# A change to a kernel

A Trainium2 kernel in raw Bass. Each change is traced through the code before it is run; then its result is given, and at the end why.

## The inputs

From the reference program:

~~~python
D_MODEL = 1024
BATCH = 1
SEQ = 2048
DEPTH = 1
C_CONV = 512
CONV_WIDTH = 31
N_HEADS = 8
HEAD_DIM = 64
H_IDX = 8
D_IDX = 64
TOPK_MAX = 256
Q_BLOCK = 128
D_FF = 2816
N_BRANCH = 2
RMS_EPS = 1e-6
LN_EPS = 1e-5
IN_SIZES = (2 * C_CONV, N_HEADS * HEAD_DIM, HEAD_DIM, HEAD_DIM, H_IDX * D_IDX, D_IDX, H_IDX, N_BRANCH * D_MODEL)
N_IN = 2 * C_CONV + N_HEADS * HEAD_DIM + 2 * HEAD_DIM + H_IDX * D_IDX + D_IDX + H_IDX + N_BRANCH * D_MODEL
kernel_name = "hybrid_conformer_conv_dsa_gated_block"
_drawn_inputs = setup_inputs
def setup_inputs(seed: int = 0) -> dict:
    key = jax.random.key(seed)
    ks = jax.random.split(key, 20)
    f32 = jnp.float32
    def nrm(k, shape, fan_in):
        return jax.random.normal(k, shape, f32) * (fan_in ** -0.5)
    def gain(k, shape):
        return 1.0 + 0.02 * jax.random.normal(k, shape, f32)
    return {
        "x": jax.random.normal(ks[0], (BATCH, SEQ, D_MODEL), f32),
        "norm_mix": gain(ks[1], (DEPTH, D_MODEL)),
        "w_in": nrm(ks[2], (DEPTH, D_MODEL, N_IN), D_MODEL),
        "b_gate": 0.02 * jax.random.normal(ks[3], (DEPTH, N_BRANCH * D_MODEL), f32),
        "conv_w": nrm(ks[4], (DEPTH, CONV_WIDTH, C_CONV), CONV_WIDTH),
        "conv_b": 0.02 * jax.random.normal(ks[5], (DEPTH, C_CONV), f32),
        "conv_ln_g": gain(ks[6], (DEPTH, C_CONV)),
        "conv_ln_b": 0.02 * jax.random.normal(ks[7], (DEPTH, C_CONV), f32),
        "w_conv_out": nrm(ks[8], (DEPTH, C_CONV, D_MODEL), C_CONV),
        "w_attn_out": nrm(ks[9], (DEPTH, N_HEADS * HEAD_DIM, D_MODEL), N_HEADS * HEAD_DIM),
        "w_out": nrm(ks[10], (DEPTH, D_MODEL, D_MODEL), D_MODEL),
        "norm_ffn": gain(ks[11], (DEPTH, D_MODEL)),
        "w_ffn_gate": nrm(ks[12], (DEPTH, D_MODEL, D_FF), D_MODEL),
        "w_ffn_up": nrm(ks[13], (DEPTH, D_MODEL, D_FF), D_MODEL),
        "w_ffn_down": nrm(ks[14], (DEPTH, D_FF, D_MODEL), D_FF),
        "norm_final": gain(ks[15], (D_MODEL,)),
    }
def setup_inputs(seed=0):
    import zlib
    import numpy as np
    out = dict(_drawn_inputs(seed))
    spreads = {}
    factors = {'b_gate': 8.0,
     'conv_b': 4.221,
     'conv_ln_g': 6.853,
     'conv_ln_b': 8.0,
     'norm_ffn': 4.074,
     'norm_final': 2.862}
    for name, (base, spread) in spreads.items():
        noise = np.random.default_rng([zlib.crc32(name.encode()), seed]).standard_normal(out[name].shape)
        drawn = base * np.exp(spread * noise) if base else spread * noise
        out[name] = __import__('jax').numpy.asarray(drawn.astype(out[name].dtype))
    for name, factor in factors.items():
        out[name] = (out[name] * factor).astype(out[name].dtype)
    return out
~~~

## The kernel

This version passes the check below. Parts that the changes do not touch are left out, as marked.

~~~python
import concourse.bass as bass
from concourse import mybir
from concourse.bass import ds
from contextlib import ExitStack
def build_block(nc, A):
    f32, f32r = mybir.dt.float32, mybir.dt.float32r
    ALU, ACT, AX = mybir.AluOpType, mybir.ActivationFunctionType, mybir.AxisListType
    P = 128
    SEQ, D = A["x"].shape[1], A["x"].shape[2]
    CC = A["conv_b"].shape[1]
    TAPS = A["conv_w"].shape[1]
    DFF = A["w_ffn_gate"].shape[2]
    HEADS, DH, TOPK = 8, 64, 256
    RMS_EPS, LN_EPS = 1e-6, 1e-5
    ROWS = 512
    GROUPS = SEQ // ROWS
    RT = ROWS // P
    KD = D // P
    KC = CC // P
    NF = DFF // P
    PARTS = [8, 8, 6]
    assert sum(PARTS) == NF
    ROUNDS = TOPK // 8
    MARK = -3.0e38
    MASKED = -3.0e37
    BIG = 1.0e30
    COL_A, COL_GT = 0, CC
    COL_Q = 2 * CC
    COL_KV = COL_Q + HEADS * DH
    COL_QI = COL_KV + 2 * DH
    COL_KIWI = COL_QI + HEADS * DH
    COL_GA = COL_KIWI + DH + HEADS
    COL_GB = COL_GA + D
    N_CONV, N_Q, N_GATE, N_CO = 2 * KC, 2 * HEADS * DH // P, KD, KC
    A_CONV, A_Q = 0, N_CONV
    A_KV = A_Q + N_Q
    A_KIWI = A_KV + 1
    A_GB = A_KIWI + 1
    A_GA = A_GB + N_GATE
    A_CO = A_GA + N_GATE
    LEN = {"A": A_CO + N_CO, "C": HEADS * DH // P + KD, "F": 3 * NF}
    ORDER = [("A", 0), ("C", 0)]
# ... lines 43 to 45 left out
    BASE, TOTAL = {}, 0
    for ph in ORDER:
        BASE[ph] = TOTAL
        TOTAL += LEN[ph[0]]
        assert LEN[ph[0]] % 2 == 0
    def blocks(g):
        return range(RT * g, RT * g + RT)
    def picks(b):
        return (b + 1) * P > TOPK
    def units(b):
        n = (b + 1) * P
        return [(s, min(512, n - s)) for s in range(0, n, 512)]
    IDX_UNITS = [sum(HEADS * len(units(b)) for b in blocks(g) if picks(b)) for g in range(GROUPS)]
    PICKED = [sum(picks(b) for b in blocks(g)) for g in range(GROUPS)]
# ... lines 60 to 68 left out
    gb_dram = nc.dram_tensor("gate_b_scratch", (GROUPS, P, KD, ROWS), f32, kind="Internal").ap()
    ma_dram = nc.dram_tensor("conv_branch_scratch", (GROUPS, P, KD, ROWS), f32, kind="Internal").ap()
    x1_dram = nc.dram_tensor("x1_scratch", (GROUPS, P, RT, D), f32, kind="Internal").ap()
    qs_dram = nc.dram_tensor("q_scratch", (GROUPS, P, HEADS, ROWS), f32, kind="Internal").ap()
    ctx = ExitStack()
    with ctx:
        def sb(name, shape, dt):
            return ctx.enter_context(nc.sbuf_tensor(name, shape, dt))
        def region(first, second):
            with nc.sbuf_tensor(*first) as a:
                pass
            return a, sb(*second)
        def sem(name):
            return ctx.enter_context(nc.semaphore(name))
        attn, HT = region(("attn", [P, 2 * KD * ROWS], f32), ("HT", [P, 2, KD, ROWS], f32r))
        GAIN = attn[:, 6 * ROWS:8 * ROWS]
        NY = attn[:, KD * ROWS:2 * KD * ROWS].rearrange("p (t d) -> p t d", t=RT)
        att = attn[:, 0:4 * ROWS].rearrange("p (j n) -> p j n", j=4)
        rsb = attn[:, 4 * ROWS:4 * ROWS + 2 * P].rearrange("p (s n) -> p s n", s=2)
        bcs = attn[:, 4 * ROWS + 2 * P:4 * ROWS + 4 * P].rearrange("p (s n) -> p s n", s=2)
        probs, HF = region(("probs", [P, 2, 2, SEQ], f32), ("HF", [P, 2, KD, ROWS], f32r))
        XR, QS = region(("XR", [P, RT, D], f32), ("QS", [P, HEADS, ROWS], f32r))
        YS, QI = region(("YS", [P, RT, D], f32), ("QI", [P, HEADS, ROWS], f32r))
        M = QI[:, :, :].rearrange("p (m a) n -> p m (a n)", m=2)
        ATS = QI[:, :, :].rearrange("p (m a) n -> p m a n", m=2)
        KH = sb("KH", [P, SEQ], f32r)
        KL = sb("KL", [P, SEQ], f32r)
        IH = sb("IH", [P, SEQ], f32r)
        IL = sb("IL", [P, SEQ], f32r)
        VV = sb("VV", [P, 2, SEQ // P, DH], f32r)
        WH = sb("WH", [P, 2, 1024], f32r)
        WL = sb("WL", [P, 2, 1024], f32r)
        RAW = sb("RAW", [P, 2, 1024], f32)
        TMP, PT = region(("TMP", [P, 4, 512], f32), ("PT", [P, 2, 2, 512], f32r))
        W = sb("W", [P, KC * (ROWS + TAPS - 1) + KC * ROWS + KD * ROWS], f32)
        XT = W[:, 0:RT * D].rearrange("p (t d) -> p t d", t=RT)
        XN = W[:, RT * D:(RT + 2) * D].rearrange("p (t d) -> p t d", t=2)
        W_USED = (RT + 2) * D
        GW = ROWS + TAPS - 1
        GLU = W[:, 0:KC * GW].rearrange("p (c n) -> p c n", c=KC)
        ACC = W[:, KC * GW:KC * GW + KC * ROWS].rearrange("p (c n) -> p c n", c=KC)
        SGA = W[:, KC * GW + KC * ROWS:].rearrange("p (c n) -> p c n", c=KD)
        SC = W[:, 0:RT * SEQ].rearrange("p (t n) -> p t n", t=RT)
        GB = W[:, 0:KD * ROWS].rearrange("p (c n) -> p c n", c=KD)
        MA = W[:, KD * ROWS:2 * KD * ROWS].rearrange("p (c n) -> p c n", c=KD)
        HIST = sb("HIST", [P, KC, TAPS - 1], f32)
        ident = sb("ident", [P, P], f32)
        identr = sb("identr", [P, P], f32r)
        meanm = sb("meanm", [P, P], f32)
        ones = sb("ones", [P, DH], f32)
        upper = sb("upper", [P, P], f32)
        dist = sb("dist", [P, 512], f32)
        vrow = W[0:44, W_USED + CC:W_USED + CC + P]
        vcol = sb("vcol", [P, 44], f32)
        cwrow = W[0:TAPS, W_USED:W_USED + CC]
        cw = sb("cw", [P, KC, 32], f32)
        wi = sb("wi", [P, RT, HEADS], f32)
        ssq = sb("ssq", [P, 4, 8], f32)
        m8 = sb("m8", [P, 8], f32)
        mx = sb("mx", [P, 2, 2], f32)
        den = sb("den", [P, 2, 2], f32)
        rs = sb("rs", [P, 2, 2], f32)
        PS = ctx.enter_context(nc.psum_tensor("PS", [P, 8, 512], f32))
        V_MIX, V_FFN, V_BG, V_CB, V_LG, V_LB = 0, 8, 16, 32, 36, 40
        w_in_slot = [sem("w_arrived0"), sem("w_arrived1")]
        w_hi, w_lo, w_used = sem("w_hi"), sem("w_lo"), sem("w_used")
        consts_in, consts_pool, vec_psum, vec_ready = sem("consts_in"), sem("consts_pool"), sem("vec_psum"), sem("vec_ready")
        identr_ready = sem("identr_ready")
        dstep, astep, gstep = sem("dve_step"), sem("act_step"), sem("pool_step")
        x_in, ssq_done, rstd_done, sqrt_done = sem("x_in"), sem("ssq_done"), sem("rstd_done"), sem("sqrt_done")
        xn_ready, xn_used, t_hi, t_ready = sem("xn_ready"), sem("xn_used"), sem("t_hi"), sem("t_ready")
        sig_done, glu_done, conv_step, conv_free = sem("sig_done"), sem("glu_done"), sem("conv_step"), sem("conv_free")
        q_hi, q_free = sem("q_hi"), sem("q_free")
        kv_copied, kv_psum, v_hi, v_ready = sem("kv_copied"), sem("kv_psum"), sem("v_hi"), sem("v_ready")
        acc_ready, mean_psum, sq_done, var_psum, ln_sqrt, ln_ready = (sem("acc_ready"), sem("mean_psum"), sem("sq_done"),
                                                                      sem("var_psum"), sem("ln_sqrt"), sem("ln_ready"))
        xc_ready, sw_done, sw_hi, sw_ready = sem("xc_ready"), sem("sw_done"), sem("sw_hi"), sem("sw_ready")
        gate_free, gb_stage, gb_out, ma_done, ma_out = sem("gate_free"), sem("gb_stage"), [sem("gb_out0"), sem("gb_out1")], sem("ma_done"), [sem("ma_out0"), sem("ma_out1")]
        qs_out, qs_in = sem("qs_out"), sem("qs_in")
        idx_psum, idx_relu, idx_sum = sem("idx_psum"), sem("idx_relu"), sem("idx_sum")
        tk_max, tk_rep = sem("topk_max"), sem("topk_replaced")
        m_ready, s_psum, max_done, exp_done = sem("mask_ready"), sem("s_psum"), sem("max_done"), sem("exp_done")
        pt_psum, pt_hi, pt_ready, pt_used = sem("pt_psum"), sem("pt_hi"), sem("pt_ready"), sem("pt_used")
        rsb_ready, pv_psum, bc_done, att_done = sem("rsb_ready"), sem("pv_psum"), sem("bc_copied"), sem("att_done")
        at_hi, at_ready = sem("at_hi"), sem("at_ready")
        gm_in, mg_sum, mg_hi, mg_ready = sem("gates_in"), sem("merged_sum"), sem("merged_hi"), sem("merged_ready")
        xr_in, wo_psum, x1_done, x1_out = sem("xr_in"), sem("wo_psum"), sem("x1_done"), sem("x1_out")
        x1_in, sg_done, up_done, h_prod, h_hi, h_ready = sem("x1_in"), sem("silu_done"), sem("up_copied"), sem("h_product"), sem("h_hi"), sem("h_ready")
        y_psum, y_copied, y_added, ny_done = sem("y_psum"), sem("y_copied"), sem("y_added"), sem("ny_done")
        gain_in, f_ssq, f_rstd, f_scaled, f_gained, y_out = sem("gain_in"), sem("f_ssq"), sem("f_rstd"), sem("f_scaled"), sem("f_gained"), sem("y_out")
        def s_bank(b, head):
            return 2 * (head % 2) if len(units(b)) <= 2 else 0
        def halves(b):
            mid = min(b + 1, 2 * ((b + 3) // 4))
            return [(0, mid), (mid, b + 1)]
        PT_END = []
        for b in range(SEQ // P):
            for j in range(HEADS // 2):
                PT_END.append((PT_END[-1] if PT_END else 0) + (b + 2) // 2)
        def att_j(j):
            return att[:, j, 0:ROWS]
        block = ctx.enter_context(nc.Block())
        @block.sync
        def _(sp):
            def load(c, slot, dst, src):
                if not isinstance(c, int) or c >= 2:
                    sp.wait_ge(w_lo, c - 1)
                sp.dma_start(dst, src).then_inc(w_in_slot[slot], 16)
            def cols(slot, k):
                return RAW[:, slot, :].rearrange("p (k n) -> p k n", k=k)
            def store_rows(g):
                for i, t in enumerate(range(RT - 1, -1, -1)):
                    sp.wait_ge(f_gained, RT * g + i + 1)
                    sp.dma_start(out_v[:, RT * g + t, :], NY[:, t, :]).then_inc(y_out, 16)
            for ph, g in ORDER:
                c0 = BASE[ph, g]
                if ph == "A":
# ... lines 186 to 188 left out
                    for col, at, n in ((COL_Q, A_Q, 4), (COL_QI, A_Q + 4, 4)):
                        with sp.Fori(0, n // 2) as i:
                            for u in range(2):
                                load(c0 + at + u + 2 * i, u, cols(u, KD), win_v[:, :, ds(col + P * u + 2 * P * i, P)])
# ... lines 193 to 232 left out
        def _(pool):
            steps = [0]
            def chained(ins):
                steps[0] += 1
                ins.then_inc(gstep, 1)
                pool.wait_ge(gstep, steps[0])
            def lo(c, slot):
                pool.wait_ge(w_hi, c + 1)
                nc.gpsimd.tensor_tensor(out=WL[:, slot, :], in0=RAW[:, slot, :], in1=WH[:, slot, :].bitcast(f32),
                                        op=ALU.subtract).then_inc(w_lo, 1)
            def lo_run(c0, n):
                with pool.Fori(0, n // 2) as i:
                    for u in range(2):
                        lo(c0 + u + 2 * i, u)
# ... lines 247 to 256 left out
            def hidden(n, base_h, up_to):
                pass
            h_done = 0
            y_done = 0
            for ph, g in ORDER:
# ... lines 262 to 265 left out
                for n in PARTS:
                    base_h = h_done
                    def product(j):
                        s = j % 2
                        pool.wait_ge(sg_done, base_h + j + 1)
                        pool.wait_ge(up_done, base_h + j + 1)
                        nc.gpsimd.tensor_tensor(out=TMP[:, s, :], in0=TMP[:, s, :], in1=TMP[:, 2 + s, :],
                                                op=ALU.mult).then_inc(h_prod, 1)
                    def h_lo(j):
                        pool.wait_ge(h_hi, base_h + j + 1)
                        nc.gpsimd.tensor_tensor(out=HT[:, 1, j, :], in0=TMP[:, j % 2, :], in1=HT[:, 0, j, :].bitcast(f32),
                                                op=ALU.subtract).then_inc(h_ready, 1)
                    def add_row(i):
                        t, half = RT - 1 - i // 2, i % 2
                        pool.wait_ge(y_copied, y_done // 2 + i // 2 + 1)
                        xr = XR[:, t, 512 * half:512 * half + 512]
                        nc.gpsimd.tensor_tensor(out=xr, in0=xr, in1=YS[:, t, 512 * half:512 * half + 512],
                                                op=ALU.add).then_inc(y_added, 1)
                    last_part = c0 + 3 * n == BASE[ph, g] + LEN["F"]
                    if c0 == BASE[ph, g]:
# ... lines 286 to 326 left out
        def _(act):
            def hi(c, slot):
                if isinstance(c, int) and c >= TOTAL:
                    return
                half = (c // 2 if isinstance(c, int) else None)
                act.wait_ge(w_in_slot[slot], hi_wait(c, slot))
                if not isinstance(c, int) or c >= 2:
                    act.wait_ge(w_used, c - 1)
                nc.scalar.activation(WH[:, slot, :], RAW[:, slot, :], ACT.Copy).then_inc(w_hi, 1)
            def hi_wait(c, slot):
                return (c - slot) * 8 + 16
            def used(c):
                act.wait_ge(w_used, c + 1)
# ... lines 340 to 346 left out
            N_CONSTS = 7
            n_step = [0]
            def row_ssq(t, src, dst, done):
                nc.scalar.activation(PS[:, 2 * t:2 * t + 2, :].rearrange("p a n -> p (a n)"), src, ACT.Square, accum_out=dst).then_inc(done, 1)
            idx_done, head_done, pt_done, pair_done, h_done, y_done = 0, 0, 0, 0, 0, 0
            norms, parts = 0, 0
# ... lines 353 to 365 left out
            def transposed_hi(dst, vec, n):
                act.wait_ge(xn_used, RT * (n + 1))
                if n == 0:
                    act.wait_ge(vec_ready, 1)
                for k in range(KD):
                    nc.scalar.activation(dst[:, 0, k, :], PS[:, k, :], ACT.Copy,
                                         scale=vcol[:, vec + k:vec + k + 1]).then_inc(t_hi, 1)
            for ph, g in ORDER:
                c0 = BASE[ph, g]
                if ph == "A":
# ... lines 376 to 412 left out
                    for j, (dst, c) in enumerate(((KH, c0 + A_KV), (IH, c0 + A_KIWI))):
# ... lines 414 to 417 left out
                        nc.scalar.activation(TMP[:, 2 + j, :], PS[:, 4 + j, :], ACT.Copy,
                                             scale=1.0 if j == 0 else HEADS ** -0.5).then_inc(kv_copied, 1)
                        hi(c + 2, c % 2)
                    for d in range(KD):
# ... lines 422 to 471 left out
                    for b in blocks(g):
                        if not picks(b):
                            continue
                        for h in range(HEADS):
                            for s, w in units(b):
                                act.wait_ge(idx_psum, idx_done + 1)
                                if idx_done >= 4:
                                    act.wait_ge(idx_sum, idx_done - 3)
                                nc.scalar.activation(TMP[:, idx_done % 4, 0:w], PS[:, idx_done % 8, 0:w], ACT.Relu,
                                                     scale=DH ** -0.5).then_inc(idx_relu, 1)
                                idx_done += 1
                elif ph == "C":
                    def evacuate(lo_t, hi_t):
                        nonlocal pt_done
                        for t2 in range(lo_t, hi_t, 2):
                            w = min(2, hi_t - t2) * 2 * P
                            s = pt_done % 2
                            act.wait_ge(pt_psum, pt_done + 1)
                            if pt_done >= 2:
                                act.wait_ge(pt_used, pt_done - 1)
                            nc.scalar.activation(PT[:, s, 0, 0:w], PS[:, 4 + s, 0:w], ACT.Copy).then_inc(pt_hi, 1)
                            pt_done += 1
                    def weigh(n):
                        s = n % 2
                        act.wait_ge(pv_psum, n + 1)
                        if n >= 2:
                            act.wait_ge(att_done, 2 * (n - 1))
                        nc.scalar.activation(bcs[:, s, :], PS[:, 6 + s, 2 * P:3 * P], ACT.Copy).then_inc(bc_done, 1)
                    pairs = [(b, j) for b in blocks(g) for j in range(HEADS // 2)]
                    for i, (b, j) in enumerate(pairs):
                        for e in range(2):
                            h = 2 * j + e
                            n = (b + 1) * P
                            act.wait_ge(max_done, head_done + 1)
                            if e == 0 and pair_done >= 2:
                                act.wait_ge(pt_psum, PT_END[pair_done - 2])
                                act.wait_ge(rsb_ready, 2 * (pair_done - 1))
                            nb = (len(units(b)))
                            bank0 = s_bank(b, head_done)
                            pr = pair_done % 2
                            nc.scalar.activation(probs[:, pr, e, 0:n],
                                                 PS[:, bank0:bank0 + nb, :].rearrange("p a n -> p (a n)")[:, 0:n], ACT.Exp,
                                                 bias=mx[:, pr, e:e + 1], scale=2.0 ** -(h + 1),
                                                 accum_out=den[:, pr, e:e + 1]).then_inc(exp_done, 1)
                            head_done += 1
                            if i > 0:
# ... lines 518 to 524 left out
                    for j in range(HEADS // 2):
                        if j == 0:
                            act.wait_ge(att_done, 2 * pair_done)
                        nc.scalar.activation(ATS[:, 0, j, :], att_j(j), ACT.Copy).then_inc(at_hi, 1)
                    act.wait_ge(m_ready, RT * (g + 1))
# ... lines 530 to 550 left out
                else:
# ... lines 552 to 556 left out
                    if g < GROUPS - 1:
                        act.wait_ge(idx_sum, sum(IDX_UNITS[:g + 2]))
                    for n in PARTS:
                        base_h = h_done
                        def h_hi_part(j):
                            act.wait_ge(h_prod, base_h + j + 1)
                            nc.scalar.activation(HT[:, 0, j, :], TMP[:, j % 2, :], ACT.Copy).then_inc(h_hi, 1)
# ... lines 564 to 583 left out
                        if last_part:
                            hi(c0 + n + 1, 1)
                        if not last_part:
                            if y_done:
                                act.wait_ge(y_added, 2 * y_done)
                            for i, t in enumerate(range(RT - 1, -1, -1)):
                                if i < RT - 1:
                                    act.wait_ge(y_psum, (RT - 1) * parts + i + 1)
                                else:
                                    used(c0 + n - 1)
                                    hi(c0 + n + 1, 1)
                                nc.scalar.activation(YS[:, t, :], PS[:, 2 * t:2 * t + 2, :].rearrange("p a n -> p (a n)"),
                                                     ACT.Copy).then_inc(y_copied, 1)
                                y_done += 1
                        parts += 1
                        c0 += n
                    for i, t in enumerate(range(RT - 1, -1, -1)):
                        act.wait_ge(ny_done, RT * g + i + 1)
                        if i == RT - 1 and g < GROUPS - 1:
                            act.dma_start(QS[:, :, :].bitcast(f32), qs_dram[g + 1]).then_inc(qs_in, 16)
                        if i:
                            act.wait_ge(f_ssq, RT * g + i)
                        nc.scalar.activation(TMP[:, 0:2, :].rearrange("p a n -> p (a n)"), NY[:, t, :], ACT.Square,
                                             accum_out=ssq[:, 3, t:t + 1]).then_inc(f_ssq, 1)
                    act.wait_ge(f_ssq, RT * (g + 1))
        @block.vector
        def _(dve):
            steps = [0]
            def chained(ins):
                steps[0] += 1
                ins.then_inc(dstep, 1)
                dve.wait_ge(dstep, steps[0])
            norms = 0
            idx_done, picked, head_done, pt_done, pair_done, conv_n, masks = 0, 0, 0, 0, 0, 0, 0
            def rstd_rows():
                nonlocal norms
                dve.wait_ge(ssq_done, RT * (norms + 1))
                ms, y, t = ssq[:, 1, 0:4], ssq[:, 2, 0:4], ssq[:, 3, 4:8]
                if norms == 0 or True:
                    nc.vector.tensor_scalar(ms, ssq[:, 0, 0:4], 1.0 / D, RMS_EPS, ALU.mult, ALU.add).then_inc(sqrt_done, 1)
                dve.wait_ge(sqrt_done, 2 * norms + 2)
                newton(ms, y, t2rows, rstd_done)
                norms += 1
            t2rows = m8[:, 0:4]
            def newton(ms, y, t, done):
                chained(nc.vector.reciprocal(y, y))
                chained(nc.vector.tensor_tensor(out=t, in0=y, in1=y, op=ALU.mult))
                chained(nc.vector.tensor_tensor(out=t, in0=t, in1=ms, op=ALU.mult))
                chained(nc.vector.tensor_scalar(t, t, -0.5, 1.5, ALU.mult, ALU.add))
                nc.vector.tensor_tensor(out=y, in0=y, in1=t, op=ALU.mult).then_inc(done, 1)
            def transposed_lo(dst, vec, n):
                for k in range(KD):
                    dve.wait_ge(t_hi, n * KD + k + 1)
                    nc.vector.scalar_tensor_tensor(out=dst[:, 1, k, :], in0=PS[:, k, :], scalar=vcol[:, vec + k:vec + k + 1],
                                                   in1=dst[:, 0, k, :].bitcast(f32), op0=ALU.mult,
                                                   op1=ALU.subtract).then_inc(t_ready, 1)
            def tap(k):
                nonlocal conv_n
                for c in range(KC):
                    if conv_n >= 1:
                        pass
                    dve.wait_ge(conv_step, KC * conv_n - KC + c + 1)
                    nc.vector.scalar_tensor_tensor(out=ACC[:, c, :], in0=GLU[:, c, k:k + ROWS], scalar=cw[:, c, k:k + 1],
                                                   in1=ACC[:, c, :], op0=ALU.mult, op1=ALU.add).then_inc(conv_step, 1)
                conv_n += 1
            def taps(k0, k1):
                nonlocal conv_n
                with dve.Fori(0, k1 - k0) as i:
                    for c in range(KC):
                        dve.wait_ge(conv_step, KC * conv_n - KC + c + 1 + KC * i)
                        nc.vector.scalar_tensor_tensor(out=ACC[:, c, :], in0=GLU[:, c, ds(k0 + i, ROWS)],
                                                       scalar=cw[:, c, ds(k0 + i, 1)], in1=ACC[:, c, :], op0=ALU.mult,
                                                       op1=ALU.add).then_inc(conv_step, 1)
                conv_n += k1 - k0
            nc.vector.memset(HIST[:, :, :], 0.0).then_inc(q_free, 4)
            dve.wait_ge(q_free, 4)
            dve.wait_ge(consts_pool, 1)
            nc.vector.tensor_copy(identr[:, :], ident[:, :]).then_inc(identr_ready, 1)
            for ph, g in ORDER:
                c0 = BASE[ph, g]
                if ph == "A":
# ... lines 665 to 677 left out
                    for c in range(KC):
                        nc.vector.tensor_scalar(ACC[:, c, :], GLU[:, c, 0:ROWS], cw[:, c, 0:1],
                                                vcol[:, V_CB + c:V_CB + c + 1], ALU.mult, ALU.add).then_inc(conv_step, 1)
                    conv_n += 1
                    for j in range(N_Q):
# ... lines 683 to 707 left out
                    taps(TAPS - 8, TAPS)
                    dve.wait_ge(conv_step, KC * conv_n)
                    nc.vector.memset(m8[:, :], 0.0).then_inc(acc_ready, 1)
                    dve.wait_ge(mean_psum, g + 1)
                    for c in range(KC):
                        nc.vector.tensor_tensor(out=ACC[:, c, :], in0=ACC[:, c, :], in1=PS[:, 6, :],
                                                op=ALU.subtract).then_inc(xc_ready, 1)
                    dve.wait_ge(var_psum, g + 1)
                    nc.vector.tensor_scalar(TMP[:, 0, :], PS[:, 7, :], LN_EPS, None, ALU.add).then_inc(ln_sqrt, 1)
                    dve.wait_ge(ln_sqrt, 2 * g + 2)
                    ms, y, t = TMP[:, 0, :], TMP[:, 1, :], TMP[:, 2, :]
                    chained(nc.vector.reciprocal(y, y))
                    chained(nc.vector.tensor_tensor(out=t, in0=y, in1=y, op=ALU.mult))
                    chained(nc.vector.tensor_tensor(out=t, in0=t, in1=ms, op=ALU.mult))
                    chained(nc.vector.tensor_scalar(t, t, -0.5, 1.5, ALU.mult, ALU.add))
                    chained(nc.vector.tensor_tensor(out=y, in0=y, in1=t, op=ALU.mult))
                    for c in range(KC):
                        nc.vector.tensor_tensor(out=ACC[:, c, :], in0=ACC[:, c, :], in1=y, op=ALU.mult).then_inc(ln_ready, 1)
                    for c in range(KC):
                        dve.wait_ge(sw_hi, KC * g + c + 1)
                        nc.vector.tensor_tensor(out=HT[:, 1, c, :], in0=ACC[:, c, :], in1=HT[:, 0, c, :].bitcast(f32),
                                                op=ALU.subtract).then_inc(sw_ready, 1)
                    for d in range(KD):
                        dve.wait_ge(w_used, c0 + A_CO + d // 2 + 1)
                        if d == 0:
                            dve.wait_ge(gate_free, KD * (g + 1))
                        nc.vector.tensor_tensor(out=SGA[:, d, :], in0=PS[:, d % 4, :], in1=SGA[:, d, :],
                                                op=ALU.mult).then_inc(ma_done, 1)
                    for s in range(2):
                        dve.wait_ge(ma_out[s], 16 * (g + 1) * KD // 2)
                    for t, b in enumerate(blocks(g)):
                        n = (b + 1) * P
                        if not picks(b):
                            chained(nc.vector.memset(SC[:, t, 0:n], MARK))
                            chained(nc.vector.tensor_tensor(out=SC[:, t, n - P:n], in0=SC[:, t, n - P:n], in1=upper[:, :],
                                                            op=ALU.add))
                            continue
                        nu = len(units(b))
                        for h in range(HEADS):
                            for u, (s, w) in enumerate(units(b)):
                                dve.wait_ge(idx_relu, idx_done + 1)
                                src = TMP[:, idx_done % 4, 0:w]
                                if h == 0:
                                    nc.vector.tensor_scalar(SC[:, t, s:s + w], src, wi[:, t, h:h + 1], None,
                                                            ALU.mult).then_inc(idx_sum, 1)
                                else:
                                    dve.wait_ge(idx_sum, idx_done - nu + 1)
                                    nc.vector.scalar_tensor_tensor(out=SC[:, t, s:s + w], in0=src, scalar=wi[:, t, h:h + 1],
                                                                   in1=SC[:, t, s:s + w], op0=ALU.mult,
                                                                   op1=ALU.add).then_inc(idx_sum, 1)
                                idx_done += 1
                        dve.wait_ge(idx_sum, idx_done)
                        chained(nc.vector.tensor_tensor(out=SC[:, t, n - P:n], in0=SC[:, t, n - P:n], in1=upper[:, :], op=ALU.add))
                    for t, b in enumerate(blocks(g)):
                        if not picks(b):
                            continue
                        n = (b + 1) * P
                        for i in range(picked * ROUNDS + 1, (picked + 1) * ROUNDS + 1):
                            nc.vector.max(m8[:, :], SC[:, t, 0:n]).then_inc(tk_max, 1)
                            dve.wait_ge(tk_max, i)
                            nc.vector.match_replace(SC[:, t, 0:n], m8[:, :], SC[:, t, 0:n], MARK).then_inc(tk_rep, 1)
                            dve.wait_ge(tk_rep, i)
                        picked += 1
                elif ph == "C":
                    def build_mask(t, b):
                        nonlocal masks
                        n = (b + 1) * P
                        chained(nc.vector.tensor_scalar(SC[:, t, 0:n], SC[:, t, 0:n], MARK, -BIG, ALU.not_equal, ALU.mult))
                        if t >= 2:
                            dve.wait_ge(s_psum, HEADS * (masks - 1))
                        for s, w in units(b):
                            ins = nc.vector.scalar_tensor_tensor(out=M[:, t % 2, s:s + w], in0=SC[:, t, s:s + w],
                                                                 scalar=float(s - b * P), in1=dist[:, 0:w], op0=ALU.add, op1=ALU.add)
                        ins.then_inc(m_ready, 1)
                        masks += 1
                    def evacuate(lo_t, hi_t):
                        nonlocal pt_done
                        for t2 in range(lo_t, hi_t, 2):
                            w = min(2, hi_t - t2) * 2 * P
                            s = pt_done % 2
                            dve.wait_ge(pt_hi, pt_done + 1)
                            nc.vector.tensor_tensor(out=PT[:, s, 1, 0:w], in0=PS[:, 4 + s, 0:w], in1=PT[:, s, 0, 0:w].bitcast(f32),
                                                    op=ALU.subtract).then_inc(pt_ready, 1)
                            pt_done += 1
                    def weigh(n, b, j):
                        s = n % 2
                        dve.wait_ge(bc_done, n + 1)
                        t = b % RT
                        for e in range(2):
                            nc.vector.tensor_tensor(out=att[DH * e:DH * e + DH, j, t * P:(t + 1) * P],
                                                    in0=PS[0:DH, 6 + s, e * P:(e + 1) * P], in1=bcs[DH * e:DH * e + DH, s, :],
                                                    op=ALU.mult).then_inc(att_done, 1)
                    pairs = [(b, j) for b in blocks(g) for j in range(HEADS // 2)]
                    for t in range(2):
                        build_mask(t, RT * g + t)
                    for i, (b, j) in enumerate(pairs):
                        pr = pair_done % 2
                        if j == 0 and b % RT >= 1 and b % RT + 1 < RT:
                            build_mask(b % RT + 1, b + 1)
                        for e in range(2):
                            h = 2 * j + e
                            n = (b + 1) * P
                            dve.wait_ge(s_psum, head_done + 1)
                            nb = len(units(b))
                            bank0 = s_bank(b, head_done)
                            chained(nc.vector.tensor_reduce(mx[:, pr, e:e + 1],
                                                            PS[:, bank0:bank0 + nb, :].rearrange("p a n -> p (a n)")[:, 0:n],
                                                            op=ALU.max, axis=AX.X))
                            nc.vector.tensor_scalar(mx[:, pr, e:e + 1], mx[:, pr, e:e + 1], -2.0 ** -(h + 1), None,
                                                    ALU.mult).then_inc(max_done, 1)
                            head_done += 1
                            if i > 0:
                                evacuate(*halves(pairs[i - 1][0])[e])
                        if i > 0:
                            weigh(pair_done - 1, *pairs[i - 1])
                        dve.wait_ge(exp_done, 2 * pair_done + 2)
                        chained(nc.vector.reciprocal(rs[:, pr, :], den[:, pr, :]))
                        if pair_done >= 2:
                            dve.wait_ge(pv_psum, pair_done - 1)
                        for e in range(2):
                            nc.vector.tensor_scalar(rsb[:, pr, DH * e:DH * e + DH], ones[:, :], rs[:, pr, e:e + 1], None,
# ... lines 829 to 838 left out
                    for d in range(KD):
                        dve.wait_ge(w_used, c0 + d // 2 + 1)
                        chained(nc.vector.tensor_tensor(out=GB[:, d, :], in0=PS[:, d % 4, :], in1=GB[:, d, :], op=ALU.mult))
                        nc.vector.tensor_tensor(out=GB[:, d, :], in0=GB[:, d, :], in1=MA[:, d, :], op=ALU.add).then_inc(mg_sum, 1)
                        if d >= 1:
                            dve.wait_ge(mg_hi, KD * g + d)
# ... lines 845 to 851 left out
                    for t in range(RT):
                        nc.vector.tensor_tensor(out=XR[:, t, :], in0=PS[:, 2 * t:2 * t + 2, :].rearrange("p a n -> p (a n)"),
                                                in1=XR[:, t, :], op=ALU.add).then_inc(x1_done, 1)
                    rstd_rows()
                    transposed_lo(HF, V_FFN, 2 * g + 1)
                else:
                    dve.wait_ge(y_added, 2 * RT * (len(PARTS) - 1) * (g + 1))
                    for i, t in enumerate(range(RT - 1, -1, -1)):
# ... lines 860 to 863 left out
                        nc.vector.tensor_tensor(out=NY[:, t, :], in0=PS[:, 2 * t:2 * t + 2, :].rearrange("p a n -> p (a n)"),
                                                in1=XR[:, t, :], op=ALU.add).then_inc(ny_done, 1)
        @block.tensor
        def _(pe):
            mm = nc.tensor.matmul
            def rows_t(n):
                for t in range(RT):
                    pe.wait_ge(xn_ready, RT * n + t + 1)
                    for k in range(KD):
                        ins = nc.tensor.transpose(PS[:, k, t * P:(t + 1) * P], XN[:, t % 2, k * P:(k + 1) * P], ident[:, :])
                    ins.then_inc(xn_used, 1)
            def col_chunk(c, slot, bank, src, ready=None, ready_at=0):
                pe.wait_ge(w_lo, c + 1)
                for k in range(KD):
                    if ready is not None:
                        pe.wait_ge(ready, ready_at + k + 1)
                    wh, wl = WH[:, slot, k * P:(k + 1) * P], WL[:, slot, k * P:(k + 1) * P]
                    mm(PS[:, bank, :], wh, src[:, 0, k, :], start=k == 0, stop=False)
                    mm(PS[:, bank, :], wh, src[:, 1, k, :], start=False, stop=False)
                    ins = mm(PS[:, bank, :], wl, src[:, 0, k, :], start=False, stop=k == KD - 1)
                ins.then_inc(w_used, 1)
            def half_chunk(c, slot, banks, src, ready=None, ready_at=0):
                pe.wait_ge(w_lo, c + 1)
                for e in range(2):
                    for k in range(KC):
                        if ready is not None:
                            pe.wait_ge(ready, ready_at + k + 1)
                        at = slice(k * 2 * P + e * P, k * 2 * P + (e + 1) * P)
                        o = PS[:, banks[e], :]
                        mm(o, WH[:, slot, at], src(0, k), start=k == 0, stop=False)
                        mm(o, WH[:, slot, at], src(1, k), start=False, stop=False)
                        ins = mm(o, WL[:, slot, at], src(0, k), start=False, stop=k == KC - 1)
                ins.then_inc(w_used, 1)
            def row_chunk(c, slot, src, k, first, last, order, row_done=None, before=None):
                pe.wait_ge(w_lo, c + 1)
                for t in order:
                    if before is not None and t in before:
                        pe.wait_ge(*before[t])
                    for part in range(2):
                        lhs = src[:, part, k, t * P:(t + 1) * P]
# ... lines 904 to 918 left out
            for ph, g in ORDER:
                c0 = BASE[ph, g]
                if ph == "A":
# ... lines 922 to 969 left out
                    for t, b in enumerate(blocks(g)):
                        if not picks(b):
                            continue
                        for h in range(HEADS):
                            for s, w in units(b):
                                if idx_done >= 8:
                                    pe.wait_ge(idx_relu, idx_done - 7)
                                o, lhs = PS[:, idx_done % 8, 0:w], QI[:, h, t * P:(t + 1) * P]
                                mm(o, lhs, IH[:, s:s + w], start=True, stop=False)
                                mm(o, lhs, IL[:, s:s + w], start=False, stop=True).then_inc(idx_psum, 1)
                                idx_done += 1
                elif ph == "C":
# ... lines 982 to 988 left out
                    def transposed_pv(n, b, lo_t, hi_t):
# ... lines 990 to 993 left out
                        def values(i, at):
                            t2 = tiles[i]
                            s = at % 2
                            pe.wait_ge(pt_ready, at + 1)
                            for k in range(t2, min(t2 + 2, b + 1)):
                                o = PS[:, 6 + pr, 0:2 * P]
                                vh, vl = VV[:, 0, k, :], VV[:, 1, k, :]
                                ph_, pl_ = PT[:, s, 0, (k - t2) * 2 * P:(k - t2 + 1) * 2 * P], PT[:, s, 1, (k - t2) * 2 * P:(k - t2 + 1) * 2 * P]
                                mm(o[0:DH, :], vh, ph_, start=k == 0, stop=False)
                                mm(o[0:DH, :], vh, pl_, start=False, stop=False)
                                ins = mm(o[0:DH, :], vl, ph_, start=False, stop=k == b)
                            ins.then_inc(pt_used, 1)
                        base = pt_done
                        for i, t2 in enumerate(tiles):
                            s = pt_done % 2
                            if pt_done >= 2:
                                pe.wait_ge(pt_ready, pt_done - 1)
                            for k in range(t2, min(t2 + 2, b + 1)):
                                for e in range(2):
# ... lines 1013 to 1020 left out
                    def finish(n):
                        pr = n % 2
                        pe.wait_ge(rsb_ready, 2 * n + 2)
                        mm(PS[:, 6 + pr, 2 * P:3 * P], rsb[:, pr, :], ident[:, :], start=True, stop=True).then_inc(pv_psum, 1)
                    pairs = [(b, j) for b in blocks(g) for j in range(HEADS // 2)]
                    last = None
                    for i, (b, j) in enumerate(pairs):
                        t = b % RT
                        for e in range(2):
# ... lines 1030 to 1033 left out
                            if head_done >= back:
                                pe.wait_ge(exp_done, head_done - back + 1)
                            bank0 = s_bank(b, head_done)
                            for u, (s, w) in enumerate(units(b)):
# ... lines 1038 to 1070 left out
                else:
                    if g < GROUPS - 1:
                        pe.wait_ge(idx_relu, sum(IDX_UNITS[:g + 2]))
                    pe.wait_ge(t_ready, KD * (2 * g + 2))
                    for p, n in enumerate(PARTS):
# ... lines 1076 to 1094 left out
_INS = ["x", "norm_mix", "w_in", "b_gate", "conv_w", "conv_b", "conv_ln_g", "conv_ln_b", "w_conv_out", "w_attn_out",
        "w_out", "norm_ffn", "w_ffn_gate", "w_ffn_up", "w_ffn_down", "norm_final"]
def kernel(**inputs):
# ... lines 1098 to 1102 left out
    for name in _INS:
        a = np.ascontiguousarray(inputs[name])
        arrays[f"in_{name}"] = a
        aps[name] = nc.dram_tensor(f"in_{name}", a.shape, mybir.dt.from_np(a.dtype), kind="ExternalInput").ap()
    aps["out"] = nc.dram_tensor("out_0", arrays["in_x"].shape, mybir.dt.float32, kind="ExternalOutput").ap()
# ... lines 1108 to 1111 left out
~~~

## The check

Each version is built for the chip and then run in the instruction-level simulator with its race detector on. The run must end, and the outputs must be finite and agree with the reference within bounds. A version can fail by a data race, a semaphore race, a deadlock, NaN or inf, wrong values, a read of memory that it has not written, or a refusal by the build. The simulator fills memory that was never written with NaN and refuses most reads of bytes that still belong to an earlier tile. The race detector takes semaphore waits and drains, with what follows from them, as order. Queue order serves between TensorE's matmuls and transposes, except in the row-tile case below; on another engine it does not order a compute instruction's write after an earlier compute instruction's read, whatever the distance. It also counts as data races, when nothing orders them, two engines on one PSUM bank and 32-partition quadrant, reads included; two matmuls from different row tiles of one tiling mode into one bank and quadrant; and two Pool instructions in which different Q7 cores both read or both write the same 16 partitions, the cores being counted from each operand's start partition. A wait on an engine's compute instruction covers its earlier compute instructions. Most reads of SBUF or PSUM bytes last written under another tensor's name are refused, padding included.

## Change 1, to the kernel above

~~~diff
--- before.py
+++ after.py
@@ -4,6 +4,7 @@
 from contextlib import ExitStack
 def build_block(nc, A):
     f32, f32r = mybir.dt.float32, mybir.dt.float32r
+    i32 = mybir.dt.int32
     ALU, ACT, AX = mybir.AluOpType, mybir.ActivationFunctionType, mybir.AxisListType
     P = 128
     SEQ, D = A["x"].shape[1], A["x"].shape[2]
@@ -125,6 +126,11 @@
         wi = sb("wi", [P, RT, HEADS], f32)
         ssq = sb("ssq", [P, 4, 8], f32)
         m8 = sb("m8", [P, 8], f32)
+        flags, ties = region(("flags", [P, 1024], mybir.dt.uint8), ("ties", [P, 512], mybir.dt.float16))
+        key, bit = sb("key", [P, RT], i32), sb("bit", [P, RT], i32)
+        cand, flip = sb("cand", [P, RT], i32), sb("flip", [P, RT], i32)
+        cnt, count, room = sb("cnt", [P, RT, 2], f32), sb("count", [P, RT], f32), sb("room", [P, RT], f32)
+        carry = sb("carry", [P, 1], f32)
         mx = sb("mx", [P, 2, 2], f32)
         den = sb("den", [P, 2, 2], f32)
         rs = sb("rs", [P, 2, 2], f32)
@@ -146,7 +152,7 @@
         gate_free, gb_stage, gb_out, ma_done, ma_out = sem("gate_free"), sem("gb_stage"), [sem("gb_out0"), sem("gb_out1")], sem("ma_done"), [sem("ma_out0"), sem("ma_out1")]
         qs_out, qs_in = sem("qs_out"), sem("qs_in")
         idx_psum, idx_relu, idx_sum = sem("idx_psum"), sem("idx_relu"), sem("idx_sum")
-        tk_max, tk_rep = sem("topk_max"), sem("topk_replaced")
+        bit_step = sem("bit_step")
         m_ready, s_psum, max_done, exp_done = sem("mask_ready"), sem("s_psum"), sem("max_done"), sem("exp_done")
         pt_psum, pt_hi, pt_ready, pt_used = sem("pt_psum"), sem("pt_hi"), sem("pt_ready"), sem("pt_used")
         rsb_ready, pv_psum, bc_done, att_done = sem("rsb_ready"), sem("pv_psum"), sem("bc_copied"), sem("att_done")
@@ -614,7 +620,8 @@
                 ins.then_inc(dstep, 1)
                 dve.wait_ge(dstep, steps[0])
             norms = 0
-            idx_done, picked, head_done, pt_done, pair_done, conv_n, masks = 0, 0, 0, 0, 0, 0, 0
+            turns, TURNS = [0], 7
+            idx_done, head_done, pt_done, pair_done, conv_n, masks = 0, 0, 0, 0, 0, 0
             def rstd_rows():
                 nonlocal norms
                 dve.wait_ge(ssq_done, RT * (norms + 1))
@@ -738,9 +745,8 @@
                     for t, b in enumerate(blocks(g)):
                         n = (b + 1) * P
                         if not picks(b):
-                            chained(nc.vector.memset(SC[:, t, 0:n], MARK))
-                            chained(nc.vector.tensor_tensor(out=SC[:, t, n - P:n], in0=SC[:, t, n - P:n], in1=upper[:, :],
-                                                            op=ALU.add))
+                            chained(nc.vector.memset(SC[:, t, 0:n], 0.0))
+                            chained(nc.vector.tensor_scalar(SC[:, t, n - P:n], upper[:, :], 0.0, None, ALU.is_lt))
                             continue
                         nu = len(units(b))
                         for h in range(HEADS):
@@ -758,26 +764,64 @@
                                 idx_done += 1
                         dve.wait_ge(idx_sum, idx_done)
                         chained(nc.vector.tensor_tensor(out=SC[:, t, n - P:n], in0=SC[:, t, n - P:n], in1=upper[:, :], op=ALU.add))
-                    for t, b in enumerate(blocks(g)):
-                        if not picks(b):
-                            continue
-                        n = (b + 1) * P
-                        for i in range(picked * ROUNDS + 1, (picked + 1) * ROUNDS + 1):
-                            nc.vector.max(m8[:, :], SC[:, t, 0:n]).then_inc(tk_max, 1)
-                            dve.wait_ge(tk_max, i)
-                            nc.vector.match_replace(SC[:, t, 0:n], m8[:, :], SC[:, t, 0:n], MARK).then_inc(tk_rep, 1)
-                            dve.wait_ge(tk_rep, i)
-                        picked += 1
+                    chosen = [(t, b) for t, b in enumerate(blocks(g)) if picks(b)]
+                    def count_rows(op):
+                        for t, b in chosen:
+                            n = (b + 1) * P
+                            for u, s in enumerate(range(0, n, 1024)):
+                                w = min(1024, n - s)
+                                ins = nc.vector.tensor_scalar(flags[:, 0:w], SC[:, t, s:s + w], cand[:, t:t + 1].bitcast(f32), 0.0,
+                                                              op, ALU.add, accum_out=cnt[:, t, u:u + 1])
+                        return ins
+                    chained(nc.vector.memset(cnt[:, :, :], 0.0))
+                    chained(nc.vector.memset(key[:, :], 0))
+                    chained(nc.vector.memset(cand[:, :], 0))
+                    chained(nc.vector.memset(bit[:, :], 1 << 30))
+                    chained(count_rows(ALU.is_ge))
+                    chained(nc.vector.tensor_tensor(out=count[:, :], in0=cnt[:, :, 0], in1=cnt[:, :, 1], op=ALU.add))
+                    chained(nc.vector.tensor_scalar(flip[:, :], count[:, :], float(TOPK), -1.0, ALU.is_lt, ALU.mult))
+                    chained(nc.vector.tensor_tensor(out=cand[:, :], in0=bit[:, :], in1=flip[:, :], op=ALU.bitwise_xor))
+                    with dve.Fori(0, 31) as i:
+                        def turn(ins):
+                            ins.then_inc(bit_step, 1)
+                            turns[0] += 1
+                            dve.wait_ge(bit_step, turns[0] + TURNS * i)
+                        before = turns[0]
+                        turn(count_rows(ALU.is_ge))
+                        turn(nc.vector.tensor_tensor(out=count[:, :], in0=cnt[:, :, 0], in1=cnt[:, :, 1], op=ALU.add))
+                        turn(nc.vector.scalar_tensor_tensor(out=cand[:, :], in0=count[:, :], scalar=float(TOPK), in1=bit[:, :],
+                                                            op0=ALU.is_ge, op1=ALU.mult))
+                        turn(nc.vector.tensor_tensor(out=key[:, :], in0=key[:, :], in1=cand[:, :], op=ALU.bitwise_or))
+                        turn(nc.vector.tensor_scalar(bit[:, :], bit[:, :], 1, None, ALU.logical_shift_right))
+                        turn(nc.vector.tensor_tensor(out=cand[:, :], in0=key[:, :], in1=bit[:, :], op=ALU.bitwise_or))
+                        turn(nc.vector.tensor_tensor(out=cand[:, :], in0=cand[:, :], in1=flip[:, :], op=ALU.bitwise_xor))
+                        assert turns[0] - before == TURNS
+                    turns[0] += 30 * TURNS
+                    chained(count_rows(ALU.is_gt))
+                    chained(nc.vector.tensor_tensor(out=count[:, :], in0=cnt[:, :, 0], in1=cnt[:, :, 1], op=ALU.add))
+                    chained(nc.vector.tensor_scalar(room[:, :], count[:, :], -1.0, float(TOPK), ALU.mult, ALU.add))
+                    for t, b in chosen:
+                        for s, w in units(b):
+                            sc, tie, kth = SC[:, t, s:s + w], ties[:, 0:w], cand[:, t:t + 1].bitcast(f32)
+                            chained(nc.vector.tensor_scalar(tie, sc, kth, None, ALU.is_equal))
+                            chained(nc.vector.tensor_tensor_scan(tie, tie, tie, carry[:, 0:1] if s else 0.0, ALU.add, ALU.bypass))
+                            chained(nc.vector.tensor_copy(carry[:, 0:1], tie[:, w - 1:w]))
+                            chained(nc.vector.tensor_scalar(tie, tie, room[:, t:t + 1], None, ALU.is_gt))
+                            chained(nc.vector.scalar_tensor_tensor(out=tie, in0=sc, scalar=kth, in1=tie, op0=ALU.is_le, op1=ALU.mult))
+                            chained(nc.vector.scalar_tensor_tensor(out=sc, in0=sc, scalar=kth, in1=tie, op0=ALU.is_lt, op1=ALU.max))
                 elif ph == "C":
                     def build_mask(t, b):
                         nonlocal masks
                         n = (b + 1) * P
-                        chained(nc.vector.tensor_scalar(SC[:, t, 0:n], SC[:, t, 0:n], MARK, -BIG, ALU.not_equal, ALU.mult))
+                        for s, w in units(b):
+                            ins = nc.vector.tensor_scalar(SC[:, t, s:s + w], SC[:, t, s:s + w], -BIG, float(s - b * P),
+                                                          ALU.mult, ALU.add)
+                        chained(ins)
                         if t >= 2:
                             dve.wait_ge(s_psum, HEADS * (masks - 1))
                         for s, w in units(b):
-                            ins = nc.vector.scalar_tensor_tensor(out=M[:, t % 2, s:s + w], in0=SC[:, t, s:s + w],
-                                                                 scalar=float(s - b * P), in1=dist[:, 0:w], op0=ALU.add, op1=ALU.add)
+                            ins = nc.vector.tensor_tensor(out=M[:, t % 2, s:s + w], in0=SC[:, t, s:s + w], in1=dist[:, 0:w],
+                                                          op=ALU.add)
                         ins.then_inc(m_ready, 1)
                         masks += 1
                     def evacuate(lo_t, hi_t):
~~~

### Trace

1. Hunks in order.
   - `i32` alias is added.
   - New SBUF: `flags` uint8 [P,1024] whose bytes become `ties` fp16 [P,512]; `key`, `bit`, `cand`, `flip` i32 [P,4]; `cnt` [P,4,2]; `count`, `room` [P,4]; `carry` [P,1].
   - `tk_max` and `tk_rep` go; `bit_step` arrives. `picked` goes; `turns` and `TURNS = 7` arrive.
   - Blocks without picking: SC becomes 0 or 1 instead of MARK or MARK plus upper.
   - The 32 rounds of max and match_replace become a 31-turn bitwise threshold search and a tie pass over SC.
   - `build_mask`: SC is scaled and offset per unit, then `dist` is added into M.

2. Space, in bytes per partition. attn 32768, probs 32768, XR and YS 32768, KH/KL/IH/IL 32768, VV 8192, WH/WL/RAW 24576, TMP 8192 and W 8312*4 = 33248 give 205280. HIST 480, four [P,P] tensors 2048, ones 256, dist 2048, vcol 176, cw 512, wi 128, ssq 128, m8 32 and mx/den/rs 48 bring 211136. The additions are 1024 + 64 + 32 + 32 + 4 = 1156, so 212292. Rounding each small tensor to 32 bytes adds about 190, giving about 212480. The usable space is about 208 KiB, so the printed allocations fit, narrowly.

3. Does the aliased pair cause a refused read? `flags` is only an output and is never read. `ties` is first written by `tensor_scalar(tie, sc, kth, None, ALU.is_equal)` over 0:w, and the scan then reads the same 0:w. No foreign-name read remains.

4. First writes of the others. Four chained memsets cover `cnt`, `key`, `cand` and `bit`. `count`, `flip` and `room` are each written whole before being read. `carry` is read only if s > 0, after the copy in unit s = 0. For g=0, t=0 and 1 have cnt 0; their candidates are computed but never compared with SC. For n = 512, slot u=1 keeps its zero; n = 2048 writes both slots.

5. Search arithmetic, nonnegative case. Candidate 0 gives at least 256 hits, so flip = 0. The first candidate is 0x40000000, which is 2.0. If hits reach 256, `(count >= 256) * bit` is a power of two, exact in fp32, and it is ORed into key. `bit` then shifts to 2^29 and cand = (key|bit)^flip. A middle trip with bit 2^15 does the same. Trip 31 tests bit 1, shifts it to 0, and leaves cand = key^flip, the threshold itself.

6. Negative case. flip = -1, so cand = ~2^30 = 0xBFFFFFFF, just above -2. Larger keys mean smaller magnitudes, so the order stays monotone. Key 0 would be NaN bits, but could it survive? Picking starts at b=2, where the first row has 257 unmasked columns, so a finite score always supplies the 256th value. -3.7e19 (0xDFFFFFFF) is already below ordinary scores, so a high bit is accepted.

7. Ties. `room` = 256 minus the strictly greater count. The scan numbers equal values from the left, at most 2048, exact in fp16; `carry` joins the units. Rank > room gives 1, `(sc <= kth) * tie` keeps it only at or below the threshold, and `(sc < kth) max tie` leaves 0 for exactly 256 chosen columns. The formula selects equal values from the left within the available room.

8. Mask. Excluded columns are 1 and chosen columns 0. `upper` must be negative above the diagonal; its fill is unseen. SC*-BIG + (s-bP), then + dist, repeats the old sum. `chained(ins)` on the last unit covers the earlier units before M reads them. The `s_psum` and `m_ready` lines stay.

9. Semaphore values. In trip i the waits are turns + 7i: 1 to 7, middle trip i=15 gives 106 to 112, last gives 211 to 217. Then `turns[0] += 30 * TURNS` sets 217, and group 1 starts at 218. Only DVE increments `bit_step`, each time just before its wait. Neither a hang nor an ambiguous wait appears.

10. Removed waits. The `tk_max`/`tk_rep` waits ordered m8 and SC. m8 leaves the top-k. SC's final write is chained, and the next group's m8 memset stands behind many chained waits. That removal exposes nothing.

11. Hazards within a turn. Every rewrite of `cand`, `bit`, `key` or `count` follows a wait on the previous step. In `count_rows` only the last instruction increments, but a wait on it covers the earlier ones, so cnt is complete before the add and cand is not overwritten early.

12. Do the unwaited writes to `flags` race? For g=3 there are eight back-to-back `tensor_scalar` instructions into flags[:,0:w]: same engine, write after write, no reader. The stated exclusion for non-TensorE queues is a write after an earlier read, which does not occur. The passing code does wait on `f_ssq` between two ScalarE junk writes to TMP, which leaves doubt. The Trainium skill's PSUM page calls the VectorE queue strict FIFO, yet its VectorE page shows that this is not visibility for a read; here nothing reads. This is the least settled point.

13. Legality. Bitwise operations have all-i32 operands; comparisons take an fp32 [P,1] scalar or a float immediate; the mixed i32/fp32 multiply uses exact powers of two. Per the Trainium skill's VectorE scalar-operand page, immediates in raw-bit mode are raw patterns, which the integer 1 for the shift needs; its encoding by the builder is unseen. Accumulation goes to fp32 `cnt` with add. The fp16 scan output is the only candidate for a precision refusal, and no printed line shows such a check for scans.

14. Weighing. Values, counts and space close. The riskiest new access is the repeated write of `flags`; the absence of any `flags` read and the wait on the last writer before `ties` limit it to overlapping dead writes. A pass is expected, with a reported race on `flags` as the main alternative.

Verdict before the run: it passes the check (chance of passing: 66 in 100).

### Result

The version failed with a data race.

~~~text
RaceCondition: Single-core race (core 0)
WRITE(flags) without proper synchronization with prior op WRITE(flags) which is DVE instruction #222, but this WRITE is only synchronized with DVE instructions through #221.
Prior Instruction I-8631 : DVE TensorScalarPtr wait:S[dve_step]>=20 out=[dt.uint8@flags_set:[[1024, 128], [1, 384]], dt.float32@cnt_set+4:[[8, 128], [1, 1]]] in=[dt.float32@W_set+4096:[[8312, 128], [1, 384]], dt.float32@cand_set+2:[[4, 128], [1, 1]], 0] op0=AluOpType.is_ge reverse0=False op1=AluOpType.add reverse1=False apply_transpose=False is_tensor_scalar_addr=False is_scalar_tensor_tensor=False is_tensor_tensor_scan=False negate_second_output=False 
Current Instruction I-8632 : DVE TensorScalarPtr out=[dt.uint8@flags_set:[[1024, 128], [1, 512]], dt.float32@cnt_set+6:[[8, 128], [1, 1]]] in=[dt.float32@W_set+6144:[[8312, 128], [1, 512]], dt.float32@cand_set+3:[[4, 128], [1, 1]], 0] op0=AluOpType.is_ge reverse0=False op1=AluOpType.add reverse1=False apply_transpose=False is_tensor_scalar_addr=False is_scalar_tensor_tensor=False is_tensor_tensor_scan=False negate_second_output=False  update:S[dve_step]++1
~~~

## Trying a fix

Step 12 raised this fault. Instruction I-8631 writes `flags[:, 0:384]` for t=2, counting into cnt+4; I-8632 writes 0:512 for t=3, counting into cnt+6, with no wait between. Every call of `count_rows` repeats this, so each write needs its own increment and wait, in the loop too.

~~~diff
--- before.py
+++ after.py
@@ -621,5 +621,5 @@
                 dve.wait_ge(dstep, steps[0])
             norms = 0
-            turns, TURNS = [0], 7
+            turns = [0]
             idx_done, head_done, pt_done, pair_done, conv_n, masks = 0, 0, 0, 0, 0, 0
             def rstd_rows():
@@ -766,17 +766,17 @@
                         chained(nc.vector.tensor_tensor(out=SC[:, t, n - P:n], in0=SC[:, t, n - P:n], in1=upper[:, :], op=ALU.add))
                     chosen = [(t, b) for t, b in enumerate(blocks(g)) if picks(b)]
-                    def count_rows(op):
+                    TURNS = 6 + sum(len(range(0, (b + 1) * P, 1024)) for t, b in chosen)
+                    def count_rows(op, step):
                         for t, b in chosen:
                             n = (b + 1) * P
                             for u, s in enumerate(range(0, n, 1024)):
                                 w = min(1024, n - s)
-                                ins = nc.vector.tensor_scalar(flags[:, 0:w], SC[:, t, s:s + w], cand[:, t:t + 1].bitcast(f32), 0.0,
-                                                              op, ALU.add, accum_out=cnt[:, t, u:u + 1])
-                        return ins
+                                step(nc.vector.tensor_scalar(flags[:, 0:w], SC[:, t, s:s + w], cand[:, t:t + 1].bitcast(f32), 0.0,
+                                                             op, ALU.add, accum_out=cnt[:, t, u:u + 1]))
                     chained(nc.vector.memset(cnt[:, :, :], 0.0))
                     chained(nc.vector.memset(key[:, :], 0))
                     chained(nc.vector.memset(cand[:, :], 0))
                     chained(nc.vector.memset(bit[:, :], 1 << 30))
-                    chained(count_rows(ALU.is_ge))
+                    count_rows(ALU.is_ge, chained)
                     chained(nc.vector.tensor_tensor(out=count[:, :], in0=cnt[:, :, 0], in1=cnt[:, :, 1], op=ALU.add))
                     chained(nc.vector.tensor_scalar(flip[:, :], count[:, :], float(TOPK), -1.0, ALU.is_lt, ALU.mult))
@@ -788,5 +788,5 @@
                             dve.wait_ge(bit_step, turns[0] + TURNS * i)
                         before = turns[0]
-                        turn(count_rows(ALU.is_ge))
+                        count_rows(ALU.is_ge, turn)
                         turn(nc.vector.tensor_tensor(out=count[:, :], in0=cnt[:, :, 0], in1=cnt[:, :, 1], op=ALU.add))
                         turn(nc.vector.scalar_tensor_tensor(out=cand[:, :], in0=count[:, :], scalar=float(TOPK), in1=bit[:, :],
@@ -798,5 +798,5 @@
                         assert turns[0] - before == TURNS
                     turns[0] += 30 * TURNS
-                    chained(count_rows(ALU.is_gt))
+                    count_rows(ALU.is_gt, chained)
                     chained(nc.vector.tensor_tensor(out=count[:, :], in0=cnt[:, :, 0], in1=cnt[:, :, 1], op=ALU.add))
                     chained(nc.vector.tensor_scalar(room[:, :], count[:, :], -1.0, float(TOPK), ALU.mult, ALU.add))
~~~

Every write to `flags` now follows a wait on the one before it. The writes per call are 2, 4, 8 and 8 over the four groups, so `TURNS` becomes 8, 10, 14 and 14, and `bit_step` ends at 31 * 46 = 1426. The assert checks each count, and no space is added. What remains is what the race hid: the integer and bitwise arithmetic of the search and the fp16 scan, neither of which had been reached. A pass is likelier than not. Chance of passing: 80 in 100.

The patched version passed the check.

The run confirms that one increment and wait per count satisfies the detector at all three calls of `count_rows`; the patched version was not run on a chip. It cures the reported race and keeps the threshold search. The outputs also agreed with the reference, so the search and the fp16 scan hold for these inputs. No other printed place needs the same mending.

## Why change 1 failed

The decisive rule comes from the check's text: outside TensorE only semaphore waits and drains, with what follows from them, count as order, and the message applies this to two overlapping writes on VectorE. A wait after the last count orders what comes later, but not the counts among themselves.

Before the change these lines also wrote the same bytes of `m8` and `SC` again and again, but with waits between. Each `max` and each `match_replace` was followed by its own wait on `tk_max` or `tk_rep`.

The repair puts that pattern back. `TURNS` is the number of counts plus 6: the add and five further turns.

Only the checker objects. `flags` is never read, each sum has its own `cnt` column, and the wait on the last count covers the earlier ones before `cnt` is read or the bytes are reused as `ties`. Either order of the dead writes gives the same result, so the repair orders writes whose order did not matter (chip not run).

The trace in hindsight. Step 12 found the right instructions and closed them wrongly. It read "The stated exclusion for non-TensorE queues is a write after an earlier read" as permission for a write after a write. The check names waits and drains as order and grants queue order only between TensorE instructions, so the absence of a separate sentence about two writes permitted nothing. That `flags` is never read bears on the chip, not on the detector.

The printed code held the clue that step 12 cited and set aside: `act.wait_ge(f_ssq, RT * g + i)` stands between ScalarE writes of unread squares to the same part of `TMP`.

Step 14 then ranked the race as a mere alternative, although the first call in group 0 already meets the detector. The arithmetic of steps 5 to 7 was not at fault: the patched version keeps it and passed.

The space total of 212292 bytes, the turn counts for `TURNS = 7` and the eight counts of group 3 recount correctly.

To carry over. When a change makes several instructions of one engine other than TensorE write overlapping bytes, such as an unused main output in one scratch buffer, check that a wait or a drain orders each write after the one before it: one wait after the last does not order the overlapping writes among themselves for this detector, even if nothing reads the buffer.
